# A change to a kernel

A Trainium2 kernel in Tile for eight cores. Each change is traced through the code before it is run; then its result is given, and at the end why.

## The inputs

From the reference program:

~~~python
D_MODEL = 1024
BATCH = 1
SEQ = 256
DEPTH = 1
GRID_W = 64
CTX_LEN = 256
HGRN_HEADS = 4
HGRN_DK = 128
HGRN_DV = 128
HGRN_W = HGRN_HEADS * HGRN_DK
GLA_HEADS = 4
GLA_DK = 64
GLA_DV = 128
GLA_WK = GLA_HEADS * GLA_DK
GLA_WV = GLA_HEADS * GLA_DV
GLA_GATE_RANK = 16
GLA_GATE_NORMALIZER = 16.0
CHUNK = 64
IN_SIZES = (HGRN_W, HGRN_W, HGRN_W, HGRN_W, HGRN_W,
            GLA_WK, GLA_WK, GLA_WV, GLA_GATE_RANK, GLA_GATE_RANK, GLA_WV,
            D_MODEL, D_MODEL)
IN_DIM = sum(IN_SIZES)
N_EXPERTS = 32
TOP_K = 4
D_EXPERT = 1024
SWIGLU_LIMIT = 7.0
SWIGLU_ALPHA = 1.702
MOE_BLOCK = 256
NORM_EPS = 1e-6
kernel_name = "hybrid_hgrn2_gla_moe_prefix_dit"
_drawn_inputs = setup_float32
def setup_float32(seed: int = 0) -> dict:
    key = jax.random.key(0)
    ks = jax.random.split(key, 27)
    nrm = lambda k, shape, s: jax.random.normal(k, shape, jnp.float32) * s
    gain = lambda k, shape: 1.0 + 0.02 * jax.random.normal(k, shape, jnp.float32)
    D, E, F = D_MODEL, N_EXPERTS, D_EXPERT
    return {
        "x": nrm(ks[0], (BATCH, SEQ, D), 1.0),
        "c": nrm(ks[1], (BATCH, D), 1.0),
        "ctx": nrm(ks[2], (BATCH, CTX_LEN, D), 1.0),
        "c_ctx": nrm(ks[3], (D,), 1.0),
        "w_ada": nrm(ks[4], (DEPTH, D, 6 * D), 0.5 * D ** -0.5),
        "b_ada": nrm(ks[5], (DEPTH, 6 * D), 0.01),
        "g_pre_mix": gain(ks[6], (DEPTH, D)),
        "g_post_mix": gain(ks[7], (DEPTH, D)),
        "g_pre_ffn": gain(ks[8], (DEPTH, D)),
        "g_post_ffn": gain(ks[9], (DEPTH, D)),
        "w_in": nrm(ks[10], (DEPTH, D, IN_DIM), D ** -0.5),
        "hgrn_lb": nrm(ks[11], (DEPTH + 1, 2, HGRN_W), 0.1),
        "hgrn_norm_w": gain(ks[12], (DEPTH, HGRN_DV)),
        "gla_gk_w2": nrm(ks[13], (DEPTH, 2, GLA_GATE_RANK, GLA_WK), GLA_GATE_RANK ** -0.5),
        "gla_gk_b": nrm(ks[14], (DEPTH, 2, GLA_WK), 0.1),
        "gla_norm_w": gain(ks[15], (DEPTH, GLA_DV)),
        "w_up_a": nrm(ks[16], (DEPTH, HGRN_W, D), HGRN_W ** -0.5),
        "w_up_b": nrm(ks[17], (DEPTH, GLA_WV, D), GLA_WV ** -0.5),
        "w_o": nrm(ks[18], (DEPTH, D, D), D ** -0.5),
        "w_router": nrm(ks[19], (DEPTH, D, E), D ** -0.5),
        "b_router": nrm(ks[20], (DEPTH, E), 0.01),
        "w_gate": nrm(ks[21], (DEPTH, E, D, F), D ** -0.5),
        "b_gate": nrm(ks[22], (DEPTH, E, F), 0.01),
        "w_up": nrm(ks[23], (DEPTH, E, D, F), D ** -0.5),
        "b_up": nrm(ks[24], (DEPTH, E, F), 0.01),
        "w_down": nrm(ks[25], (DEPTH, E, F, D), F ** -0.5),
        "b_down": nrm(ks[26], (DEPTH, E, D), 0.01),
    }
def setup_float32(seed=0):
    import zlib
    import numpy as np
    out = dict(_drawn_inputs(seed))
    spreads = {}
    factors = {'g_post_mix': 4.354,
     'g_post_ffn': 8.0,
     'hgrn_norm_w': 7.767,
     'gla_norm_w': 4.674,
     'b_router': 2.9,
     'b_gate': 8.0,
     'b_up': 8.0,
     'b_down': 8.0}
    for name, (base, spread) in spreads.items():
        noise = np.random.default_rng([zlib.crc32(name.encode()), seed]).standard_normal(out[name].shape)
        drawn = base * np.exp(spread * noise) if base else spread * noise
        out[name] = __import__('jax').numpy.asarray(drawn.astype(out[name].dtype))
    for name, factor in factors.items():
        out[name] = (out[name] * factor).astype(out[name].dtype)
    return out
def setup_inputs():
    return {k: jnp.asarray(v).astype(jnp.bfloat16) for k, v in setup_float32(0).items()}
~~~

## The kernel

This version passes the check below.

~~~python
import numpy as np
import concourse.bass as bass
import concourse.tile as tile
from concourse import mybir
F32 = mybir.dt.float32
F16 = mybir.dt.float16
BF = mybir.dt.bfloat16
U16 = mybir.dt.uint16
I32 = mybir.dt.int32
AF = mybir.ActivationFunctionType
OP = mybir.AluOpType
AX = mybir.AxisListType
P = 128
EPS = 1e-6
CAP = 128
GROUPS = [list(range(8))]
def input_shard_spec():
    k = ("core_a", "core_b", "hbm")
    e = (None, k, None, None)
    b = (None, k, None)
    return {
        "w_gate": e, "w_up": e, "w_down": e, "b_gate": b, "b_up": b, "b_down": b,
        "w_up_a": (None, None, k), "w_up_b": (None, None, k), "w_o": b,
    }
def _consts():
    p = np.arange(P)[:, None]
    q = np.arange(P)[None, :]
    f32 = [np.eye(P)]
    f32.append(((p // 64 == q // 64) & (p % 16 == q % 16)) * 1.0)
    f32 += [np.where(p < 64, 1.0, -1.0), np.where(p < 64, -1.0, 1.0), np.where(p < 64, 0.0, -1.0), np.where(p < 64, 1.0, 0.0)]
    f16 = [np.eye(P), (p < q) * 1.0, np.broadcast_to(q - 1000.0, (P, P))]
    for ql in range(2):
        f16.append((np.arange(32)[None, :] == ql * 16 + p % 16) * 1.0)
    f16.append(np.concatenate([np.repeat(np.eye(4), P, axis=1), np.zeros((P - 4, 4 * P))]))
    same = p // 64 == q // 64
    msk = [same & (p <= q)] * 4 + [same & (p >= q)] * 4
    cat = lambda l, d: np.ascontiguousarray(np.concatenate(l, axis=1).astype(d))
    return cat(f32, np.float32), cat(f16, np.float16), cat([m * 1 for m in msk], np.uint16)
class Arena:
    def __init__(self, pool, base, end):
        self.pool, self.at, self.end = pool, base, end
    def __call__(self, name, shape, dt, at=None):
        n = int(np.prod(shape[1:])) * SZ[dt]
        n = (n + 31) // 32 * 32
        if at is None:
            at = self.at
            self.at += n
        assert at + n <= self.end, (name, at, n, self.end)
        return self.pool.tile(shape, dt, name=name, tag=name, offset=at)
SZ = {F32: 4, F16: 2, BF: 2, U16: 2, I32: 4}
def kernel(tc, ins, outs):
    nc = tc.nc
    V, A, T, G, S = nc.vector, nc.scalar, nc.tensor, nc.gpsimd, nc.sync
    out = outs[0]
    t32, t16, tmk = _consts()
    ctab, ctab16, ctabm = nc.inline_tensor(t32, name="ctab"), nc.inline_tensor(t16, name="ctab16"), nc.inline_tensor(tmk, name="ctabm")
    SYNC = mybir.DependencyInfo(mybir.DependencyClass.Sync, mybir.DependencyReason.DATA)
    with tc.sbuf_pool(name="sb", bufs=1) as sb, tc.psum_pool(name="ps", bufs=1) as pp, tc.manual_schedule():
        SLOT = 16384
        NS = 10
        XB = NS * SLOT + 11 * 1024 + 512
        hi = Arena(sb, NS * SLOT, XB)
        xa = Arena(sb, XB, 212800)
        lo = Arena(sb, 5 * SLOT, 8 * SLOT)
        lo2 = Arena(sb, 8 * SLOT, NS * SLOT)
        pcount = [0]
        def ps(shape, dt, bank, name=None):
            pcount[0] += 1
            nm = name or f"ps{pcount[0]}"
            return pp.tile(shape, dt, name=nm, tag=nm, offset=bank * 2048)
        def after(ins_, dep):
            tc.add_manual_dep(ins_.ins, dep.ins.name, SYNC, reason="order")
        cc, blocks = [None], []
        def open_(outs_, n):
            blocks.append(tc.collective(replica_groups=GROUPS, shared_outs=[o[:] for o in outs_], sems=n))
            cc[0] = blocks[-1].__enter__()
        def close():
            blocks.pop().__exit__(None, None, None)
        ctb = hi("ctb", [P, 260], F32)
        idf, blk = ctb[:, 0:128], ctb[:, 128:256]
        s_, ns_, nb_, fm_ = (ctb[:, 256 + k : 257 + k] for k in range(4))
        cth = hi("cth", [P, 960], F16)
        idh, tri, iot = cth[:, 0:128], cth[:, 128:256], cth[:, 256:384]
        selR = [cth[:, 384 + 32 * k : 416 + 32 * k] for k in range(2)]
        sel4 = cth[0:4, 448:960].rearrange("p (e n) -> p e n", e=4)
        ones = hi("ones", [P, P], F32)
        oneh = hi("oneh", [P, P], F16)
        idb = hi("idb", [P, P], BF)
        epst = hi("epst", [P, 1], F32)
        vc = lo("vc", [16, P], BF)
        v1 = lo("v1", [56, P], BF)
        v2 = lo("v2", [P, P], BF)
        xt = lo("xt", [P, 4, 1024], BF)
        wada1 = lo("wada1", [P, 8, 256], BF)
        SCR = lo.at
        scr = lo("scr", [P, 1024], BF)
        scr2 = lo("scr2", [P, 1024], BF)
        dg = lo("dg", [P, 2, 4, P], F16)
        ma1 = hi("ma1", [P, 8, 4], F32)
        open_([ma1], 1)
        A.preload_act_table_set("natural_log_exp_and_others")
        pids = S.partition_id()
        pidg = G.partition_id()
        A.dma_start(out=vc[0:8, :], in_=ins["c"][0].rearrange("(k p) -> k p", p=P))
        A.dma_start(out=vc[8:16, :], in_=ins["c_ctx"].rearrange("(k p) -> k p", p=P))
        A.dma_start(out=ctb[:], in_=ctab[:, :])
        wav = ins["w_ada"][0].rearrange("(k p) f -> p k f", p=P)
        S.dma_start(out=wada1[:], in_=wav[:, :, bass.ds(pids * 256, 256)])
        A.dma_start(out=xt[:, 0:2, :], in_=ins["ctx"][0].rearrange("(t p) d -> p t d", p=P))
        S.dma_start(out=v1[8:56, :], in_=ins["b_ada"][0].rearrange("(k p) -> k p", p=P))
        S.dma_start(out=v1[0:8, :], in_=ins["g_pre_mix"][0].rearrange("(k p) -> k p", p=P))
        A.dma_start(out=xt[:, 2:4, :], in_=ins["x"][0].rearrange("(t p) d -> p t d", p=P))
        V.memset(epst[:], EPS)
        V.memset(v2[:], 0.0)
        wiv = ins["w_in"][0].rearrange("(k p) f -> p k f", p=P)
        def pair(dst, lo_, width, reg, n):
            return [S.dma_start(out=dst(d), in_=wiv[:, :, bass.ds(reg + (lo_ + d * width), n)]) for d in range(2)]
        wz = lo("wz", [P, 8, 2, 64], BF)
        wr = lo("wr", [P, 8, 32], BF)
        w2 = lo("w2", [32, P], BF)
        wg = lo("wg", [P, 8, 2, P], BF)
        wq = lo("wq", [P, 8, P], BF)
        wv = lo("wv", [P, 8, 2, 128], BF)
        wog = lo("wog", [P, 8, P], BF)
        wmg = lo("wmg", [P, 8, 2, 128], BF)
        wada2 = lo("wada2", [P, 8, 512], BF)
        G.memset(w2[:], 0.0)
        G.memset(wg[:], 0.0)
        V.memset(ones[:], 1.0)
        V.memset(oneh[:], 1.0)
        G.dma_start(out=w2[0:16, 0:32], in_=ins["gla_gk_w2"][0, 0][:, bass.ds(pidg * 32, 32)])
        G.dma_start(out=w2[16:32, 64:96], in_=ins["gla_gk_w2"][0, 1][:, bass.ds(pidg * 32, 32)])
        G.dma_start(out=v2[32:34, :].rearrange("l (d c) -> l d c", d=2), in_=ins["hgrn_lb"][:, :, bass.ds(pidg * 64, 64)])
        G.dma_start(
            out=v2[34:35, :].rearrange("l (d c) -> l d c", d=2)[:, :, 0:32],
            in_=ins["gla_gk_b"][0:1, :, bass.ds(pidg * 32, 32)],
        )
        HF = lo2.at
        hf = lo2("hf", [P, 8, 256], F32)
        hT = lo2("hT", [P, 8, 512], F16)
        hL = lo2("hL", [P, 8, 256], F16)
        V.tensor_copy(idb[:], idf)
        pc_ = ps([P, 16], BF, 0)
        T.transpose(pc_[:], vc[:], idb[0:16, 0:16])
        ce = hi("ce", [P, 16], F32)
        cf = hi("cf", [P, 16], F32)
        cT = hi("cT", [P, 2, 2, 8], F16)
        A.activation(ce[:], pc_[:], AF.Exp, scale=-1.0)
        V.tensor_scalar(ce[:], ce[:], 1.0, None, OP.add)
        V.reciprocal(ce[:], ce[:])
        V.tensor_tensor(cf[:], pc_[:], ce[:], OP.mult)
        V.tensor_copy(cT[:, 0].rearrange("p a k -> p (a k)"), cf[:])
        V.tensor_tensor(cT[:, 1].rearrange("p a k -> p (a k)"), cf[:], cT[:, 0].rearrange("p a k -> p (a k)"), OP.subtract)
        pm1 = ps([P, 2, 2, 2], F32, 1)
        for j in range(2):
            for k in range(8):
                T.matmul(pm1[:, j].rearrange("p h a -> p (h a)"), lhsT=wada1[:, k, j * 128 : (j + 1) * 128], rhs=cT[:, :, :, k].rearrange("p h a -> p (h a)"), start=k == 0, stop=k == 7)
        md1 = hi("md1", [P, 2, 2], F32)
        V.tensor_copy(md1[:], pm1[:, :, 0])
        V.tensor_tensor(md1[:], md1[:], pm1[:, :, 1], OP.add)
        def send(i, dst, src, **kw):
            return cc[0].remote_dma_broadcast_einops(kw.pop("view", dst), src, remote_sem=cc[0].sems[i], **kw)
        def recv(i, dst, inc):
            cc[0].wait_inc(cc[0].sems[i], inc, acquire=[dst])
        inc = send(0, ma1[:], md1[:].rearrange("p a b -> p (a b)"), repeat="R p f -> S p R f")
        trig1 = cc[0].last_trigger
        recv(0, ma1[:], inc)
        close()
        hp = pids // 2
        sp_ = pids % 2
        hpg = pidg // 2
        v1b = lo("v1b", [26, P], BF)
        mk = xa("mk", [P, 2, 4, P], U16)
        late = [S.dma_start(out=wr[:], in_=wiv[:, :, 3584:3616])]
        late += pair(lambda d: wz[:, :, d, :], 512, 512, pids * 64, 64)
        late += pair(lambda d: wv[:, :, d, :], 1536, 1536, hp * 128, 128)
        late += pair(lambda d: wg[:, :, d, 0:32], 2560, 256, pids * 32, 32)
        late += [S.dma_start(out=wq[:, :, 0:64], in_=wiv[:, :, bass.ds(pids * 64, 64)])]
        late += [S.dma_start(out=wada2[:], in_=wav[:, :, bass.ds(pids * 512 + 2048, 512)])]
        late += [S.dma_start(out=wog[:], in_=wiv[:, :, bass.ds(hp * 128 + sp_ * (3616 - 2048) + 2048, 128)])]
        late += pair(lambda d: wmg[:, :, d, :], 4128, 1024, pids * 128, 128)
        for d in late[:3]:
            after(d, trig1)
        G.dma_start(out=cth[:], in_=ctab16[:, :])
        G.dma_start(out=mk[:], in_=ctabm[:, :].rearrange("p (d c i) -> p d c i", d=2, c=4))
        for r, nm in ((0, "g_post_mix"), (8, "g_pre_ffn"), (16, "g_post_ffn")):
            G.dma_start(out=v1b[r : r + 8, :], in_=ins[nm][0].rearrange("(k p) -> k p", p=P))
        G.dma_start(out=v1b[24:25, :], in_=ins["hgrn_norm_w"][:, :])
        G.dma_start(out=v1b[25:26, :], in_=ins["gla_norm_w"][:, :])
        slots = []
        loads = []
        def load(e, m, at, paced=True):
            w = sb.tile([P, 8, 1024], BF, name=f"ew{len(slots)}", tag=f"ew{len(slots)}", offset=at)
            src = ins[("w_gate", "w_up", "w_down")[m]][0, e].rearrange("(k p) f -> p k f", p=P)
            for q in range(8):
                d = S.dma_start(out=w[:, q : q + 1, :], in_=src[:, q : q + 1, :])
                if paced:
                    after(d, loads[-4] if len(loads) >= 4 else late[8 + len(loads)])
                    loads.append(d)
            slots.append(w)
            return w
        xw = Arena(sb, 212800 - 7168, 212800)
        wup = xw("wup", [P, 8, 128], BF)
        wo = xw("wo", [P, 1024], BF)
        S.dma_start(out=wup[:, 0:4, :], in_=ins["w_up_a"][0].rearrange("(k p) f -> p k f", p=P))
        S.dma_start(out=wup[:, 4:8, :], in_=ins["w_up_b"][0].rearrange("(k p) f -> p k f", p=P))
        S.dma_start(out=wo[:], in_=ins["w_o"][0])
        xs = xw("xs", [P, 256], BF)
        for b in range(2):
            for q in range(4):
                S.dma_start(out=xs[b * 64 + q * 16 : b * 64 + q * 16 + 16, :], in_=ins["x"][0, bass.ds(pids * 16 + 128 * b, 16), q * 256 : q * 256 + 256])
        wrt = xw("wrt", [P, 8, 32], BF)
        S.dma_start(out=wrt[:], in_=ins["w_router"][0].rearrange("(k p) e -> p k e", p=P))
        brt = xw("brt", [32, 32], BF)
        S.dma_start(out=brt[:], in_=ins["b_router"][0:1, :].broadcast_to([32, 32]))
        ws = [load(i // 3, i % 3, i * SLOT) for i in range(5)]
        wrf = xw("wrf", [P, 8, 32], F32)
        ssq = hi("ssq", [P, 4], F32)
        rst = hi("rst", [P, 4], F32)
        for t in range(4):
            if t % 2 == 0:
                A.activation(scr[:], xt[:, t, :], AF.Square, accum_out=ssq[:, t : t + 1])
            else:
                V.scalar_tensor_tensor(scr2[:], xt[:, t, :], 1.0, xt[:, t, :], OP.mult, OP.mult, accum_out=ssq[:, t : t + 1])
        A.activation(rst[:], ssq[:], AF.Ln, scale=1.0 / 1024, bias=epst[:])
        A.activation(rst[:], rst[:], AF.Exp, scale=-0.5)
        for t in range(4):
            V.tensor_scalar(dg[:, 0, t, :], idf, rst[:, t : t + 1], None, OP.mult)
        for t in range(4):
            V.scalar_tensor_tensor(dg[:, 1, t, :], idf, rst[:, t : t + 1], dg[:, 0, t, :], OP.mult, OP.subtract)
        pv1 = ps([P, 56], BF, 2)
        T.transpose(pv1[:], v1[:], idb[0:56, 0:56])
        vec1 = hi("vec1", [P, 56], F32)
        V.tensor_copy(vec1[:], pv1[:])
        bada = vec1[:, 8:56]
        pv2 = ps([P, P], BF, 3)
        T.transpose(pv2[:], v2[:], idb[:])
        vec2 = hi("vec2", [P, 3], F32)
        V.tensor_copy(vec2[:], pv2[:, 32:35])
        ab = hi("ab", [P, 2, 2, 8], F32)
        t1 = hi("t1", [P, 2, 8], F32)
        mav = ma1[:].rearrange("p r (j w) -> p w (r j)", j=2)
        V.tensor_tensor(ab[:, 1], mav[:, :, 0:8], bada[:, 0:8].unsqueeze(1).broadcast_to([P, 2, 8]), OP.add)
        V.tensor_tensor(t1[:], mav[:, :, 8:16], bada[:, 8:16].unsqueeze(1).broadcast_to([P, 2, 8]), OP.add)
        V.scalar_tensor_tensor(ab[:, 0], t1[:], 1.0, vec1[:, 0:8].unsqueeze(1).broadcast_to([P, 2, 8]), OP.add, OP.mult)
        G.tensor_copy(wg[:, :, :, 64:96], wg[:, :, :, 0:32])
        G.tensor_copy(wq[:, :, 64:128], wq[:, :, 0:64])
        for k in range(8):
            pt = ps([P, 512], F32, (k + 4) % 8)
            for t in (2, 3, 0, 1):
                for l_ in range(2):
                    T.matmul(pt[:, t * 128 : (t + 1) * 128], lhsT=xt[:, t, k * 128 : (k + 1) * 128], rhs=dg[:, l_, t, :], start=l_ == 0, stop=l_ == 1)
            A.activation(hf[:, k, :], pt[:, 256:512], AF.Identity, scale=ab[:, 0, 0, k : k + 1], bias=ab[:, 1, 0, k : k + 1])
            V.tensor_scalar(hT[:, k, 0:256], pt[:, 0:256], ab[:, 0, 1, k : k + 1], ab[:, 1, 1, k : k + 1], OP.mult, OP.add)
            V.tensor_copy(hT[:, k, 256:512], hf[:, k, :])
        for k in range(0, 8, 2):
            G.tensor_tensor(hL[:, k : k + 2, :], hf[:, k : k + 2, :], hT[:, k : k + 2, 256:512], OP.subtract)
        ma2 = hi("ma2", [P, 8, 4], F32)
        gsn = lo2("gsn", [P, 8, 2, 16], F32)
        grc = lo2("grc", [P, 8, 32], F32)
        orc = lo2("orc", [P, 8, 64], F32)
        open_([ma2, grc, orc], 3)
        lb = hi("lb", [P, 4], F32)
        V.tensor_tensor(lb[:, 0:1], vec2[:, 1:2], vec2[:, 0:1], OP.subtract)
        A.activation(lb[:, 0:1], lb[:, 0:1], AF.Exp)
        V.tensor_scalar(lb[:, 0:1], lb[:, 0:1], 1.0, None, OP.add)
        V.reciprocal(lb[:, 1:2], lb[:, 0:1])
        V.tensor_scalar(lb[:, 2:3], lb[:, 1:2], -1.0, 1.0, OP.mult, OP.add)
        V.tensor_scalar(lb[:, 3:4], lb[:, 1:2], 1.0, None, OP.subtract)
        lb0, oml, nom = lb[:, 1:2], lb[:, 2:3], lb[:, 3:4]
        gkb = vec2[:, 2:3]
        ngkb = hi("ngkb", [P, 1], F32)
        V.tensor_scalar(ngkb[:], gkb, -1.0, None, OP.mult)
        def proj(psl, w, movs):
            n = 8 * len(movs)
            for i in range(n):
                T.matmul(psl, lhsT=w(i % 8), rhs=movs[i // 8](i % 8), start=i == 0, stop=i == n - 1)
        allt = lambda k: hT[:, k, :]
        xtok = lambda k: hT[:, k, 256:512]
        xlow = lambda k: hL[:, k, :]
        vsb = xa("vsb", [P, 4, 256], F16)
        def proj_v(half):
            pv = ps([P, 2, 256], F32, 5 + half)
            for t2 in range(2):
                t = half * 2 + t2
                n = 16 if half else 8
                for i in range(n):
                    st = hL[:, i % 8, t2 * 128 : (t2 + 1) * 128] if i >= 8 else hT[:, i, t * 128 : (t + 1) * 128]
                    T.matmul(pv[:, t2, :], lhsT=st, rhs=wv[:, i % 8].rearrange("p d c -> p (d c)"), start=i == 0, stop=i == n - 1)
            return pv
        pr = ps([32, 512], F32, 1)
        pz = ps([P, 512], F32, 0)
        for k in range(8):
            T.matmul(pr[:], lhsT=wr[:, k, :], rhs=allt(k), start=k == 0, stop=k == 7)
            T.matmul(pz[:], lhsT=wz[:, k].rearrange("p d c -> p (d c)"), rhs=allt(k), start=k == 0, stop=k == 7)
        rT = lo("rT", [32, 512], F16, at=SCR)
        A.copy(rT[:], pr[:])
        pgk = ps([P, 512], F32, 2)
        proj(pgk[:], lambda k: wg[:, k, 1, :], [allt])
        pgg = ps([P, 512], F32, 3)
        T.matmul(pgg[:], lhsT=w2[:], rhs=rT[:], start=True, stop=True)
        pq = ps([P, 2, 256], F32, 4)
        proj(pq[:, 0, :], lambda k: wq[:, k, :], [xtok, xlow])
        proj(pq[:, 1, :], lambda k: wg[:, k, 0, :], [xtok, xlow])
        pv0 = proj_v(0)
        pv1_ = proj_v(1)
        ws.append(load(1, 2, 5 * SLOT))
        pm2 = ps([P, 4, 2], F32, 7)
        for j in range(4):
            for k in range(8):
                T.matmul(pm2[:, j], lhsT=wada2[:, k, j * 128 : (j + 1) * 128], rhs=cT[:, :, 0, k], start=k == 0, stop=k == 7)
        G_ = xa("G_", [P, 2, 512], F32)
        CU = xa("CU", [P, 2, 512], F32)
        KEY = xa("KEY", [P, 2, 512], F32)
        QT = xa("QT", [P, 2, 256], F32)
        EA = xa.at
        ea, eb, la, tn = (xa(n, [P, 512], F32) for n in ("ea", "eb", "la", "tn"))
        one512 = xa("one512", [P, 512], BF)
        V.memset(one512[:], 1.0)
        AA = G_
        A.activation(ea[:], pz[:], AF.Exp, scale=-1.0)
        A.activation(eb[:], pgg[:], AF.Exp, scale=-1.0, bias=ngkb[:])
        V.tensor_scalar(ea[:], ea[:], 1e30, None, OP.min)
        V.tensor_scalar(eb[:], eb[:], 1e30, None, OP.min)
        A.activation(la[:], ea[:], AF.Ln, bias=1.0)
        A.activation(ea[:], ea[:], AF.Ln, scale=lb0, bias=1.0)
        A.activation(eb[:], eb[:], AF.Ln, bias=1.0)
        V.tensor_scalar(tn[:], pgg[:], gkb, 1.0 / 16, OP.add, OP.mult)
        V.tensor_tensor(G_[:, 0, :], ea[:], la[:], OP.subtract)
        A.activation(la[:], la[:], AF.Exp, scale=-1.0)
        G.tensor_scalar(KEY[:, 0, :], la[:], nom, oml, OP.mult, OP.add)
        V.tensor_tensor_scan(CU[:, 0, :], one512[:], G_[:, 0, :], 0.0, OP.mult, OP.add)
        V.scalar_tensor_tensor(AA[:, 0], G_[:, 0], nb_, CU[:, 0], OP.mult, OP.add)
        V.scalar_tensor_tensor(G_[:, 1, :], eb[:], -1.0 / 16, tn[:], OP.mult, OP.min)
        V.tensor_tensor_scan(CU[:, 1, :], one512[:], G_[:, 1, :], 0.0, OP.mult, OP.add)
        V.scalar_tensor_tensor(AA[:, 1], G_[:, 1], nb_, CU[:, 1], OP.mult, OP.add)
        A.copy(KEY[:, 1, :], pgk[:])
        A.copy(QT[:, 0, :], pq[:, 0, :])
        A.mul(QT[:, 1, :], pq[:, 1, :], 0.125)
        W4D = [P, 2, 4, 64]
        v4 = lambda ap: ap.rearrange("p u (c t) -> p u c t", c=4)
        bc = lambda r: r[:].unsqueeze(3).broadcast_to(W4D)
        midc = hi("midc", [P, 2, 4], F32)
        RM = xa.at
        rm = xa("rm", [P, 2, 256], F32)
        V.tensor_copy(midc[:], AA[:, :, 256 + 32 : 512 : 64])
        V.tensor_tensor(v4(rm[:]), v4(AA[:, :, 256:512]), bc(midc), OP.subtract)
        V.tensor_scalar(rm[:], rm[:], 80.0, -80.0, OP.min, OP.max)
        BD = hi("BD", [P, 2, 5], F32)
        G.tensor_copy(BD[:], CU[:, :, 255:512:64])
        RS = hi("RS", [P, 2, 4], F32)
        RE = hi("RE", [P, 2, 4], F32)
        bE = hi("bE", [P, 2], F32)
        G.tensor_scalar(bE[:], BD[:, :, 0], fm_, None, OP.mult)
        for dst, l_ in ((RE, 1), (RS, 0)):
            G.tensor_copy(dst[0:64], BD[0:64, :, l_ : l_ + 4])
            G.tensor_copy(dst[64:128], BD[64:128, :, 1 - l_ : 5 - l_])
        XS = hi("XS", [P, 2, 4], F32)
        XE = hi("XE", [P, 2, 4], F32)
        DC = hi("DC", [P, 2, 4], F32)
        G.tensor_tensor(XE[:], midc[:], RE[:], OP.subtract)
        G.tensor_tensor(XS[:], midc[:], RS[:], OP.subtract)
        G.tensor_tensor(DC[:], BD[:, :, 1:5], BD[:, :, 0:4], OP.subtract)
        hq = Arena(sb, HF, HF + 8192)
        kdc = hq("kdc", [P, 2, 256], F32)
        kct = hq("kct", [P, 2, 256], F16)
        qA = hq("qA", [P, 2, 256], F32)
        kA = hq("kA", [P, 2, 256], F32)
        qS = hq("qS", [P, 2, 256], F16)
        kE = lo2("kE", [P, 2, 256], F16)
        for u in range(2):
            A.activation(kdc[:, u, :], AA[:, u, 0:256], AF.Exp, scale=ns_, bias=bE[:, u : u + 1])
        A.activation(kA[:], rm[:], AF.Exp, scale=ns_)
        A.activation(XE[:], XE[:], AF.Exp, scale=ns_)
        A.activation(qA[:], rm[:], AF.Exp, scale=s_)
        A.activation(XS[:], XS[:], AF.Exp, scale=s_)
        A.activation(DC[:], DC[:], AF.Exp)
        A.copy(vsb[:, 0:2, :], pv0[:])
        A.copy(vsb[:, 2:4, :], pv1_[:])
        V.tensor_tensor(kA[:], kA[:], KEY[:, :, 256:512], OP.mult)
        V.tensor_tensor(v4(kE[:]), v4(kA[:]), bc(XE), OP.mult)
        V.tensor_tensor(qA[:], qA[:], QT[:], OP.mult)
        G.tensor_tensor(kct[:], kdc[:], KEY[:, :, 0:256], OP.mult)
        G.tensor_tensor(v4(qS[:]), v4(qA[:]), bc(XS), OP.mult)
        md2 = hi("md2", [P, 4], F32)
        V.tensor_copy(md2[:], pm2[:, :, 0])
        V.tensor_tensor(md2[:], md2[:], pm2[:, :, 1], OP.add)
        pkt = [ps([P, 4, P], F16, 2), ps([P, 4, P], F16, 7)]
        kT = lo2("kT", [P, 8, P], F16)
        sm = lo2("sm", [P, 2, 4, P], F16)
        G.memset(sm[:], 0.0)
        inc = send(0, ma2[:], md2[:], repeat="R p f -> S p R f")
        recv(0, ma2[:], inc)
        G.tensor_copy(wrf[:], wrt[:])
        pss = [ps([P, 2, 2, P], F32, d) for d in range(2)]
        def turn(i, src):
            for u in range(2):
                for t in range(2):
                    T.transpose(pkt[i][:, u * 2 + t, :], src[:, u, t * 128 : (t + 1) * 128], idh)
            A.copy(kT[:, 4 - 4 * i : 8 - 4 * i], pkt[i][:])
        turn(1, kct)
        turn(0, kE)
        pkv = [ps([P, 2, 2, P], F32, 4 + par) for par in range(2)]
        for u in range(2):
            for t in range(2):
                for par in range(2):
                    r = slice(par * 64, par * 64 + 64)
                    T.matmul(pkv[par][:, u, t, :], lhsT=kT[r, 4 + u * 2 + t, :], rhs=vsb[r, 2 + t, u * 128 : (u + 1) * 128], start=True, stop=True)
        psc = ps([P, 2, P], F32, 3)
        for u in range(2):
            for t in range(2):
                T.matmul(psc[:, u, :], lhsT=kT[:, u * 2 + t, :], rhs=vsb[:, t, u * 128 : (u + 1) * 128], start=t == 0, stop=t == 1)
        for d in range(2):
            for u in range(2):
                for t in range(2):
                    r = slice(d * 64, d * 64 + 64)
                    cs = slice(t * 128, t * 128 + 128)
                    T.matmul(pss[d][:, u, t, :], lhsT=kA[r, u, cs], rhs=qA[r, u, cs], start=True, stop=True)
        pg1 = ps([P, 256], F32, 2, name="pg1")
        proj(pg1[:], lambda k: wog[:, k, :], [xtok, xlow])
        ST = lo2("ST", [P, 2, 4, P], F16)
        V.tensor_copy(ST[0:64, :, 0, :], psc[0:64])
        V.tensor_copy(ST[64:128, :, 3, :], psc[64:128])
        for step in range(3):
            for u in range(2):
                c = step
                V.scalar_tensor_tensor(
                    ST[0:64, u, c + 1, :], ST[0:64, u, c, :], DC[0:64, u, c : c + 1], pkv[c % 2][0:64, u, c // 2, :], OP.mult, OP.add
                )
                c = 3 - step
                V.scalar_tensor_tensor(
                    ST[64:128, u, c - 1, :], ST[64:128, u, c, :], DC[64:128, u, c : c + 1], pkv[c % 2][64:128, u, c // 2, :], OP.mult, OP.add
                )
            if step < 2:
                V.copy_predicated(sm[:, step], mk[:, step], pss[step][:].rearrange("p u t i -> p (u t) i"))
        po = ps([P, 2, 256], F32, 6)
        osn = xa("osn", [P, 8, 2, 2, 16], F32, at=RM)
        gv4 = lambda ap: ap.rearrange("p (b s t) -> p s b t", b=2, s=8)
        for u in range(2):
            for t in range(2):
                o_ = po[:, u, t * 128 : (t + 1) * 128]
                vv_ = vsb[:, 2 + t, u * 128 : (u + 1) * 128]
                T.matmul(o_, lhsT=vv_, rhs=sm[:, 0, u * 2 + t, :], start=True, stop=False)
                T.matmul(o_, lhsT=vv_, rhs=sm[:, 1, u * 2 + t, :], start=False, stop=True)
                for c2 in range(2):
                    c = t * 2 + c2
                    T.matmul(
                        po[:, u, c * 64 : c * 64 + 64], lhsT=ST[:, u, c, :], rhs=qS[:, u, c * 64 : c * 64 + 64], start=False, stop=True,
                        skip_group_check=True,
                    )
        ge = xa("ge", [P, 3, 256], F32, at=EA)
        def sig(dst, src):
            A.activation(dst, src, AF.Exp, scale=-1.0)
            A.activation(dst, dst, AF.Ln, bias=1.0)
            A.activation(dst, dst, AF.Exp, scale=-1.0)
        sig(ge[:, 2, :], pg1[:])
        V.tensor_tensor(gsn[:], gv4(ge[:, 2, :]), gv4(pg1[:]), OP.mult)
        inc1 = send(1, grc[:], gsn[:].rearrange("p s b t -> p s (b t)"), rearrange="R p S f -> S p R f")
        V.tensor_copy(osn[:, :, 0], gv4(po[:, 0, :]))
        A.copy(osn[:, :, 1], gv4(po[:, 1, :]))
        inc = send(2, orc[:], osn[:].rearrange("p s u b t -> p s (u b t)"), rearrange="R p S f -> S p R f")
        recv(1, grc[:], inc1)
        recv(2, orc[:], inc)
        close()
        pg0 = ps([P, 2, 256], F32, 0)
        for d in range(2):
            proj(pg0[:, d, :], lambda k: wmg[:, k, d, :], [xtok])
        sig(ge[:, 0:2, :], pg0[:])
        sgT = ge[:, 0:2, :]
        xm = Arena(sb, XB + 4096, 212800)
        b4 = xm("b4", [P, 3, 1024], BF)
        selb = xm("selb", [P, 4, P], BF)
        V.memset(b4[:], 0.0)
        for i, nm in enumerate(("b_gate", "b_up", "b_down")):
            A.dma_start(out=b4[0:4, i, :], in_=ins[nm][0])
        G.tensor_copy(selb[:].rearrange("p e n -> p (e n)"), cth[:, 448:960])
        pv3 = ps([P, 26], BF, 3)
        T.transpose(pv3[:], v1b[:], idb[0:26, 0:26])
        vec3 = hi("vec3", [P, 26], F32)
        V.tensor_copy(vec3[:], pv3[:])
        ws.append(load(2, 0, 6 * SLOT))
        ws.append(load(2, 1, 7 * SLOT))
        mo = hi("mo", [P, 32], F32)
        V.tensor_tensor(mo[:], ma2[:].rearrange("p r f -> p (r f)"), bada[:, 16:48], OP.add)
        vv = hi("vv", [P, 4, 2, 4], F32)
        qh = lambda ap: ap.rearrange("p (q h) -> p h q", h=2)
        V.tensor_tensor(vv[:, 0], qh(mo[:, 0:8]), qh(vec3[:, 0:8]), OP.mult)
        V.scalar_tensor_tensor(vv[:, 1], qh(mo[:, 16:24]), 1.0, qh(vec3[:, 8:16]), OP.add, OP.mult)
        V.tensor_copy(vv[:, 2], qh(mo[:, 8:16]))
        V.tensor_tensor(vv[:, 3], qh(mo[:, 24:32]), qh(vec3[:, 16:24]), OP.mult)
        vlh = xa("vlh", [P, 8, 2, 4, 16], F32, at=EA + 4096)
        for b in range(2):
            V.tensor_copy(vlh[:, :, b], vv[:].rearrange("p v h q -> p (v h) q").unsqueeze(3).broadcast_to([P, 8, 4, 16]))
        vbc = hi("vbc", [P, 4, 256], F32)
        gt1g, sc2g, sh2, gt2g = (vbc[:, i, :] for i in range(4))
        mx = Arena(sb, HF, HF + 20 * 1024)
        mx2 = Arena(sb, HF + 24 * 1024, HF + 31 * 1024)
        roA = mx("roA", [P, 8, 256], F16)
        mrc = mx("mrc", [P, 2, 1024], F16)
        open_([roA, mrc], 2)
        ov = orc[:].rearrange("p (h s) (u t) -> p h s u t", s=2, u=2)
        om = mx("om", [P, 2, 4, 32], F32)
        for u in range(2):
            V.tensor_tensor(om[:, u], ov[:, :, 0, u, :], ov[:, :, 1, u, :], OP.add)
        osq = mx("osq", [P, 256], F32)
        omf = om[:].rearrange("p u h t -> p (u h t)")
        A.activation(osq[:], omf, AF.Square)
        pss_ = ps([P, 256], F32, 0)
        T.matmul(pss_[:], lhsT=ones[:], rhs=osq[:], start=True, stop=True)
        rr = mx("rr", [P, 256], F32)
        A.activation(rr[:], pss_[:], AF.Ln, scale=1.0 / 128, bias=epst[:])
        A.activation(rr[:], rr[:], AF.Exp, scale=-0.5)
        gv = grc[:].rearrange("p (h u) t -> p u h t", u=2)
        for u in range(2):
            V.scalar_tensor_tensor(om[:, u], om[:, u], vec3[:, 24 + u : 25 + u], gv[:, u], OP.mult, OP.mult)
        ro = mx("ro", [P, 256], F16)
        V.tensor_tensor(ro[:], omf, rr[:], OP.mult)
        recv(0, roA[:], send(0, roA[:], ro[:], repeat="R p f -> S p R f"))
        py = ps([P, 2, 256], F32, 1)
        for u in range(2):
            for h in range(4):
                i = u * 4 + h
                T.matmul(
                    py[:, u, :].rearrange("p (b r t) -> p r b t", b=2, r=8), lhsT=wup[:, i, :],
                    rhs=roA[:, :, i * 32 : i * 32 + 32].rearrange("p r (b t) -> p r b t", b=2), start=h == 0, stop=h == 3,
                )
        pvv = [ps([P, 4, 128], F32, 2), ps([P, 4, 128], F32, 3)]
        for i in range(8):
            T.matmul(pvv[i // 4][:, i % 4, :], lhsT=vlh[:, i].rearrange("p b q t -> p (b q t)"), rhs=idf, start=True, stop=True)
        yg = mx("yg", [P, 2, 256], F32)
        V.tensor_tensor(yg[:], sgT, py[:], OP.mult)
        zT = mx("zT", [P, 256], F16)
        V.tensor_tensor(zT[:], yg[:, 0], yg[:, 1], OP.add)
        msn = mx("msn", [P, 2, 1024], F16)
        for b in range(2):
            for h in range(2):
                pm = ps([P, 512], F32, 4 + b * 2 + h)
                T.matmul(pm[:], lhsT=zT[:, b * 128 : (b + 1) * 128], rhs=wo[:, h * 512 : (h + 1) * 512], start=True, stop=True)
                (V.tensor_copy if h else A.copy)(msn[:, b, h * 512 : (h + 1) * 512], pm[:])
        def reduce8(dst_bank, i, src, dst):
            recv(i, dst[:], send(i, dst[:], src[:], rearrange="R (S t) b f -> S (R t) b f"))
            pr_ = ps([P, 256], F32, dst_bank)
            for j in range(4):
                b, qh = j // 2, j % 2
                for ql in range(2):
                    q = qh * 2 + ql
                    T.matmul(pr_[32 * j : 32 * j + 32, :], lhsT=selR[ql], rhs=dst[:, b, q * 256 : q * 256 + 256], start=ql == 0, stop=ql == 1)
            return pr_
        def rstd(src, name, bank, arena):
            sq = arena(name + "q", [P, 256], F32)
            ss = arena(name + "s", [P, 1], F32)
            A.activation(sq[:], src, AF.Square, accum_out=ss[:])
            p_ = ps([P, 1], F32, bank)
            T.matmul(p_[:], lhsT=blk, rhs=ss[:], start=True, stop=True)
            r_ = arena(name + "r", [P, 1], F32)
            A.activation(r_[:], p_[:], AF.Ln, scale=1.0 / 1024, bias=epst[:])
            A.activation(r_[:], r_[:], AF.Exp, scale=-0.5)
            return r_[:]
        for i in range(2):
            A.copy(vbc[:, 2 * i : 2 * i + 2, :].rearrange("p v f -> p (v f)"), pvv[i][:].rearrange("p a f -> p (a f)"))
        pmr = reduce8(6, 1, msn, mrc)
        close()
        htok = xm("htok", [P, 2, 1024], F16, at=XB)
        Wm = xm("Wm", [P, 2, 4], F32)
        open_([htok, Wm], 2)
        r1 = rstd(pmr[:], "r1", 7, mx2)
        mg = mx2("mg", [P, 256], F32)
        V.tensor_tensor(mg[:], pmr[:], gt1g, OP.mult)
        x1 = hi("x1", [P, 256], F32)
        V.scalar_tensor_tensor(x1[:], mg[:], r1, xs[:], OP.mult, OP.add)
        r2 = rstd(x1[:], "r2", 0, mx2)
        V.tensor_tensor(mg[:], x1[:], sc2g, OP.mult)
        h2 = mx2("h2", [P, 256], F32)
        V.scalar_tensor_tensor(h2[:], mg[:], r2, sh2, OP.mult, OP.add)
        h2h = mx2("h2h", [P, 256], F16)
        A.copy(h2h[:], h2[:])
        inch = send(
            0, htok[:], h2h[:].rearrange_multi_partition("(c t) f -> c t f", t=16), view=htok[:].rearrange("p b (q f) -> p (b q) f", q=4),
            repeat="R c t f -> S (R t) c f",
        )
        pht = ps([P, 2, P], F32, 1)
        for c in range(2):
            T.transpose(pht[:, c, :], h2[:, c * 128 : (c + 1) * 128], idf)
        hTr = mx2("hTr", [P, 2, 4, 2, 16], F32)
        for c in range(2):
            (V.tensor_copy if c else A.copy)(hTr[:, c].rearrange("p q b t -> p b q t"), pht[:, c].rearrange("p (b q t) -> p b q t", b=2, q=4))
        plg = ps([32, 32], F32, 2)
        for k in range(8):
            q, c = k // 2, k % 2
            T.matmul(
                plg[:], lhsT=hTr[:, c, q].rearrange("p b t -> p (b t)"), rhs=wrf[:, k, :], start=k == 0, stop=k == 7
            )
        lg = mx2("lg", [32, 32], F32)
        V.tensor_tensor(lg[:], plg[:], brt[:], OP.add)
        m8 = mx2("m8", [32, 8], F32)
        V.max(m8[:], lg[:])
        nm = mx2("nm", [32, 1], F32)
        V.tensor_scalar(nm[:], m8[:, 0:1], -1.0, None, OP.mult)
        ex = mx2("ex", [32, 32], F32)
        A.activation(ex[:], lg[:], AF.Exp, bias=nm[:])
        wts = mx2("wts", [32, 32], F32)
        sm_ = mx2("sm_", [32, 1], F32)
        V.scalar_tensor_tensor(wts[:], lg[:], m8[:, 3:4], ex[:], OP.is_ge, OP.mult, accum_out=sm_[:])
        V.reciprocal(sm_[:], sm_[:])
        V.tensor_scalar(wts[:], wts[:], sm_[:], None, OP.mult)
        incw = send(1, Wm[:], wts[:].rearrange_multi_partition("(b t) e -> b t e", b=2), rearrange="R b t (S e) -> S (R t) b e")
        pA = [ps([P, 4, CAP], F32, 4 + i, name=f"pA{i}") for i in range(2)]
        pgu = [ps([P, 2, 2, CAP], F32, 6 + i, name=f"pgu{i}") for i in range(2)]
        for p_ in pgu:
            V.memset(p_[:], 0.0)
        recv(0, htok[:], inch)
        recv(1, Wm[:], incw)
        close()
        ws += [load(i // 3, i % 3, (i % NS) * SLOT) for i in range(8, 12)]
        Wh = xm("Wh", [P, 2, 4], F16)
        M = xm("M", [P, 2, 4], F16)
        V.tensor_scalar(M[:], Wm[:], 0.0, None, OP.is_gt)
        ppos = ps([P, 3, 4], F32, 3)
        T.matmul(ppos[:, 2, :], lhsT=oneh[:], rhs=M[:, 0, :], start=True, stop=False)
        T.matmul(ppos[:, 2, :], lhsT=oneh[:], rhs=M[:, 1, :], start=False, stop=True)
        T.matmul(ppos[:, 0, :], lhsT=tri, rhs=M[:, 0, :], start=True, stop=True)
        T.matmul(ppos[:, 1, :], lhsT=tri, rhs=M[:, 1, :], start=True, stop=False)
        T.matmul(ppos[:, 1, :], lhsT=oneh[:], rhs=M[:, 0, :], start=False, stop=True)
        cnt = xm("cnt", [1, 8], I32)
        cmx = xm("cmx", [1, 1], F32)
        pos = xm("pos", [P, 2, 4], F32)
        Sx = xm("Sx", [P, 4, 2, CAP], BF)
        V.tensor_scalar(cnt[:, 0:4], ppos[0:1, 2, :], 1.0, float(CAP), OP.max, OP.min)
        V.scalar_tensor_tensor(pos[:], M[:], -1000.0, ppos[:, 0:2, :], OP.mult, OP.add)
        def places(e):
            for b in range(2):
                V.tensor_scalar(Sx[:, e, b, :], iot, pos[:, b, e : e + 1], None, OP.is_equal)
        places(0)
        V.tensor_reduce(cmx[:], ppos[0:1, 2, :], AX.X, OP.max)
        V.tensor_copy(cnt[:, 4:5], cmx[:])
        V.tensor_copy(Wh[:], Wm[:])
        for e in range(1, 4):
            places(e)
        regs = {}
        def count(e):
            n_e = T.value_load(cnt[0:1, e : e + 1], min_val=1, max_val=CAP)
            regs[e] = T.shape_register(e)
            T.move_shape([regs[e]], [[(1, n_e)]])
        SGMAX = float(1.0 / (1.0 + np.exp(-1.702 * 7.0)))
        xg = [xm(f"xg{i}", [P, 8, CAP], BF) for i in range(4)]
        Px = xm("Px", [P, 4, 2, P], BF)
        act = [xm(f"act{i}", [P, 8, CAP], BF) for i in range(2)]
        yT = xm("yT", [P, 8, CAP], F16)
        yw = [xm("yw0", [P, 1024], F16)]
        wn = xm("wn", [P, 4], F32)
        tmp = [[xm(f"{v}{i}", [P, 2, CAP], F16) for v in ("gm", "uc", "sg", "tt")] for i in range(2)]
        flat = lambda p_: p_[:].rearrange("p a n -> p (a n)")
        def gather(e, pg):
            for h in range(2):
                for k in range(4):
                    for b in range(2):
                        d0 = (h * 4 + k) * 128
                        T.matmul(pg[h][:, k, :], lhsT=htok[:, b, d0 : d0 + 128], rhs=Sx[:, e, b, :], start=b == 0, stop=b == 1)
                (V.tensor_copy if h else A.copy)(xg[e][:, h * 4 : h * 4 + 4, :], pg[h][:])
        def weights(es, pw):
            for e in es:
                for b in range(2):
                    T.matmul(pw[:, e : e + 1], lhsT=Sx[:, e, b, :], rhs=Wh[:, b, e : e + 1], start=b == 0, stop=b == 1)
            V.tensor_copy(wn[:, es[0] : es[-1] + 1], pw[:, es[0] : es[-1] + 1])
        def lists(es, pt_):
            for e in es:
                for b in range(2):
                    T.matmul(pt_[:, (e - es[0]) * 2 + b, :], lhsT=Sx[:, e, b, :], rhs=idh, start=True, stop=True)
            A.copy(Px[:, es[0] : es[-1] + 1].rearrange("p e b n -> p (e b) n"), pt_[:, 0 : 2 * len(es)])
        def gate_up(e, fp, sh):
            pg = pgu[fp % 2]
            wj = ws[e * 3 : e * 3 + 2]
            for f2 in range(2):
                fs = slice((fp * 2 + f2) * 128, (fp * 2 + f2 + 1) * 128)
                for j in range(2):
                    T.matmul(sh(pg[:, j, f2, :]), lhsT=b4[:, j, fs], rhs=sh(selb[:, e, :]), start=True, stop=False)
                    for k in range(8):
                        T.matmul(sh(pg[:, j, f2, :]), lhsT=wj[j][:, k, fs], rhs=sh(xg[e][:, k, :]), start=False, stop=k == 7)
            gm, uc, sg, tt = tmp[fp % 2]
            A.activation(sg[:], pg[:, 0], AF.Sigmoid, scale=1.702)
            V.tensor_scalar(gm[:], pg[:, 0], 7.0, None, OP.min)
            V.tensor_scalar(uc[:], pg[:, 1], 7.0, -7.0, OP.min, OP.max)
            V.scalar_tensor_tensor(tt[:], uc[:], 1.0, gm[:], OP.add, OP.mult)
            V.scalar_tensor_tensor(act[e % 2][:, fp * 2 : fp * 2 + 2, :], sg[:], SGMAX, tt[:], OP.min, OP.mult)
        def evac_y(e):
            y = yw[e % 2]
            A.activation(y[:, 0:512], flat(pA[0]), AF.Copy, scale=wn[:, e : e + 1])
            V.tensor_scalar(y[:, 512:1024], flat(pA[1]), wn[:, e : e + 1], None, OP.mult)
        def down_T(e, sh):
            wd = ws[e * 3 + 2]
            for d in range(8):
                o_ = sh(pA[d // 4][:, d % 4, :])
                T.matmul(o_, lhsT=b4[:, 2, d * 128 : d * 128 + 128], rhs=sh(selb[:, e, :]), start=True, stop=False)
                for f in range(8):
                    T.matmul(o_, lhsT=wd[:, f, d * 128 : d * 128 + 128], rhs=sh(act[e % 2][:, f, :]), start=False, stop=f == 7)
            A.copy(yT[:, 0:4, :], pA[0][:])
            V.tensor_copy(yT[:, 4:8, :], pA[1][:])
        def turn_y(e):
            for d in range(8):
                T.matmul(pA[d // 4][:, d % 4, :], lhsT=yT[:, d, :], rhs=idh, start=True, stop=True)
            evac_y(e)
        def down(e):
            wd = ws[e * 3 + 2]
            for h in range(2):
                T.matmul(flat(pA[h]), lhsT=sel4[:, e, :], rhs=b4[0:4, 2, h * 512 : (h + 1) * 512], start=True, stop=False)
            for f in range(8):
                for h in range(2):
                    T.matmul(flat(pA[h]), lhsT=act[e % 2][:, f, :], rhs=wd[:, f, h * 512 : (h + 1) * 512], start=False, stop=f == 7)
            evac_y(e)
        pac = []
        def combine(e, first):
            for h in range(2):
                for b in range(2):
                    T.matmul(
                        pac[b * 2 + h][:], lhsT=Px[:, e, b, :], rhs=yw[e % 2][:, h * 512 : (h + 1) * 512], start=first, stop=True,
                        skip_group_check=True,
                    )
        dyn = lambda e: (lambda ap: ap.shape_from_register(regs[e]))
        pG = [ps([P, 4, CAP], F32, i, name=f"pG{i}") for i in range(2)]
        gather(0, pG)
        gather(1, pA)
        count(0)
        gate_up(0, 0, dyn(0))
        gather(2, pG)
        gate_up(0, 1, dyn(0))
        gather(3, pA)
        count(1)
        gate_up(0, 2, dyn(0))
        weights(range(4), ps([P, 4], F32, 3)[:])
        lists([0, 1], ps([P, 4, P], F32, 2)[:])
        gate_up(0, 3, dyn(0))
        lists([2, 3], ps([P, 4, P], F32, 1)[:])
        count(2)
        gate_up(1, 0, dyn(1))
        gate_up(1, 1, dyn(1))
        down_T(0, dyn(0))
        count(3)
        over = nc.values_load(cnt[0:1, 4:5], min_val=0, max_val=256)
        gate_up(1, 2, dyn(1))
        gate_up(1, 3, dyn(1))
        turn_y(0)
        fin = Arena(sb, 2 * SLOT, 4 * SLOT)
        yw.append(fin("yw1", [P, 1024], F16))
        pac += [ps([P, 512], F32, i, name=f"pac{i}") for i in range(4)]
        gate_up(2, 0, dyn(2))
        gate_up(2, 1, dyn(2))
        combine(0, True)
        down_T(1, dyn(1))
        gate_up(2, 2, dyn(2))
        gate_up(2, 3, dyn(2))
        turn_y(1)
        frc = fin("frc", [P, 2, 1024], F16)
        oall = fin("oall", [P, 2, 1024], BF)
        fsn = fin("fsn", [P, 2, 1024], F16)
        down_T(2, dyn(2))
        combine(1, False)
        turn_y(2)
        gate_up(3, 0, dyn(3))
        combine(2, False)
        for fp in range(1, 4):
            gate_up(3, fp, dyn(3))
        down(3)
        combine(3, False)
        def evac_f():
            for b in range(2):
                for h in range(2):
                    (V.tensor_copy if h else A.copy)(fsn[:, b, h * 512 : (h + 1) * 512], pac[b * 2 + h][:])
        evac_f()
        with tc.If(over > CAP, preferred_fallthrough_block=False):
            same = lambda ap: ap
            V.tensor_scalar(pos[:], pos[:], float(-CAP), None, OP.add)
            for e in range(4):
                places(e)
            for e in range(4):
                gather(e, pA)
                for m in range(3):
                    ws[e * 3 + m] = load(e, m, (4 + m) * SLOT, False)
                for fp in range(4):
                    gate_up(e, fp, same)
                weights([e], flat(pA[0]))
                lists([e], pA[1][:])
                down(e)
                combine(e, False)
            evac_f()
        A.preload_act_table_set("natural_log_exp_and_others")
        open_([frc, oall], 2)
        pfr = reduce8(4, 0, fsn, frc)
        r3 = rstd(pfr[:], "r3", 5, fin)
        fo = fin("fo", [P, 256], F32)
        V.tensor_tensor(fo[:], pfr[:], gt2g, OP.mult)
        fob = fin("fob", [P, 256], BF)
        V.scalar_tensor_tensor(fob[:], fo[:], r3, x1[:], OP.mult, OP.add)
        inc = send(
            1, oall[:], fob[:].rearrange_multi_partition("(c t) f -> c t f", t=16), view=oall[:].rearrange("p b (q f) -> p (b q) f", q=4),
            repeat="R c t f -> S (R t) c f",
        )
        recv(1, oall[:], inc)
        close()
        S.dma_start(out=out[0, 0:128, :], in_=oall[:, 0, :])
        A.dma_start(out=out[0, 128:256, :], in_=oall[:, 1, :])
~~~

## The check

Each version is built for the chip and then run in the instruction-level simulator with its race detector on. The run must end, and the outputs must be finite and agree with the reference within bounds. A version can fail by a data race, a semaphore race, a deadlock, NaN or inf, wrong values, a read of memory that it has not written, or a refusal by the build. The simulator fills memory that was never written with NaN and refuses most reads of bytes that still belong to an earlier tile. Tile gives a tile its slot at its first write; tiles of one tag take their slots in the order in which the code first writes them, while other ready work may be reordered; a deadlock over slots is found when the kernel is built. The race detector takes semaphore waits and drains, with what follows from them, as order. Queue order serves between TensorE's matmuls and transposes, except in the row-tile case below; on another engine it does not order a compute instruction's write after an earlier compute instruction's read, whatever the distance. It also counts as data races, when nothing orders them, two engines on one PSUM bank and 32-partition quadrant, reads included; two matmuls from different row tiles of one tiling mode into one bank and quadrant; and two Pool instructions in which different Q7 cores both read or both write the same 16 partitions, the cores being counted from each operand's start partition. A wait on an engine's compute instruction covers its earlier compute instructions. Most reads of SBUF or PSUM bytes last written under another tensor's name are refused, padding included.

## Change 1, to the kernel above

~~~diff
--- before.py
+++ after.py
@@ -31,7 +31,7 @@
     f16 = [np.eye(P), (p < q) * 1.0, np.broadcast_to(q - 1000.0, (P, P))]
     for ql in range(2):
         f16.append((np.arange(32)[None, :] == ql * 16 + p % 16) * 1.0)
-    f16.append(np.concatenate([np.repeat(np.eye(4), P, axis=1), np.zeros((P - 4, 4 * P))]))
+    f16.append(np.concatenate([np.repeat(np.eye(4), P, axis=1), np.zeros((28, 4 * P)), np.ones((1, 4 * P)), np.zeros((P - 33, 4 * P))]))
     same = p // 64 == q // 64
     msk = [same & (p <= q)] * 4 + [same & (p >= q)] * 4
     cat = lambda l, d: np.ascontiguousarray(np.concatenate(l, axis=1).astype(d))
@@ -471,6 +471,7 @@
         b4 = xm("b4", [P, 3, 1024], BF)
         selb = xm("selb", [P, 4, P], BF)
         V.memset(b4[:], 0.0)
+        V.memset(b4[32:33, 1, :], 1.0)
         for i, nm in enumerate(("b_gate", "b_up", "b_down")):
             A.dma_start(out=b4[0:4, i, :], in_=ins[nm][0])
         G.tensor_copy(selb[:].rearrange("p e n -> p (e n)"), cth[:, 448:960])
@@ -636,11 +637,15 @@
         V.tensor_copy(Wh[:], Wm[:])
         for e in range(1, 4):
             places(e)
-        regs = {}
+        regs, vregs, aregs = {}, {}, {}
         def count(e):
             n_e = T.value_load(cnt[0:1, e : e + 1], min_val=1, max_val=CAP)
             regs[e] = T.shape_register(e)
             T.move_shape([regs[e]], [[(1, n_e)]])
+            for eng, rg in ((V, vregs), (A, aregs)):
+                m_e = eng.value_load(cnt[0:1, e : e + 1], min_val=1, max_val=CAP)
+                rg[e] = eng.shape_register(e)
+                eng.move_shape([rg[e]], [[(1, m_e), (CAP, 2)]])
         SGMAX = float(1.0 / (1.0 + np.exp(-1.702 * 7.0)))
         xg = [xm(f"xg{i}", [P, 8, CAP], BF) for i in range(4)]
         Px = xm("Px", [P, 4, 2, P], BF)
@@ -667,6 +672,11 @@
                 for b in range(2):
                     T.matmul(pt_[:, (e - es[0]) * 2 + b, :], lhsT=Sx[:, e, b, :], rhs=idh, start=True, stop=True)
             A.copy(Px[:, es[0] : es[-1] + 1].rearrange("p e b n -> p (e b) n"), pt_[:, 0 : 2 * len(es)])
+        same = lambda ap: ap
+        later = []
+        def flush():
+            while later:
+                later.pop(0)()
         def gate_up(e, fp, sh):
             pg = pgu[fp % 2]
             wj = ws[e * 3 : e * 3 + 2]
@@ -677,11 +687,20 @@
                     for k in range(8):
                         T.matmul(sh(pg[:, j, f2, :]), lhsT=wj[j][:, k, fs], rhs=sh(xg[e][:, k, :]), start=False, stop=k == 7)
             gm, uc, sg, tt = tmp[fp % 2]
-            A.activation(sg[:], pg[:, 0], AF.Sigmoid, scale=1.702)
-            V.tensor_scalar(gm[:], pg[:, 0], 7.0, None, OP.min)
-            V.tensor_scalar(uc[:], pg[:, 1], 7.0, -7.0, OP.min, OP.max)
-            V.scalar_tensor_tensor(tt[:], uc[:], 1.0, gm[:], OP.add, OP.mult)
-            V.scalar_tensor_tensor(act[e % 2][:, fp * 2 : fp * 2 + 2, :], sg[:], SGMAX, tt[:], OP.min, OP.mult)
+            va, vv_ = (lambda ap: ap.shape_from_register(aregs[e])), (lambda ap: ap.shape_from_register(vregs[e]))
+            if sh is same:
+                va = vv_ = same
+            A.activation(va(sg[:]), va(pg[:, 0]), AF.Sigmoid, scale=1.702)
+            V.tensor_scalar(vv_(gm[:]), vv_(pg[:, 0]), 7.0, None, OP.min)
+            V.tensor_scalar(vv_(uc[:]), vv_(pg[:, 1]), 8.0, -6.0, OP.min, OP.max)
+            if e < 3 and sh is not same:
+                G.tensor_tensor(tt[:], uc[:], gm[:], OP.mult)
+            else:
+                V.tensor_tensor(tt[:], uc[:], gm[:], OP.mult)
+            flush()
+            later.append(lambda: V.scalar_tensor_tensor(act[e % 2][:, fp * 2 : fp * 2 + 2, :], sg[:], SGMAX, tt[:], OP.min, OP.mult))
+            if sh is same or fp == 3 or e == 3:
+                flush()
         def evac_y(e):
             y = yw[e % 2]
             A.activation(y[:, 0:512], flat(pA[0]), AF.Copy, scale=wn[:, e : e + 1])
@@ -767,7 +786,6 @@
                     (V.tensor_copy if h else A.copy)(fsn[:, b, h * 512 : (h + 1) * 512], pac[b * 2 + h][:])
         evac_f()
         with tc.If(over > CAP, preferred_fallthrough_block=False):
-            same = lambda ap: ap
             V.tensor_scalar(pos[:], pos[:], float(-CAP), None, OP.add)
             for e in range(4):
                 places(e)
~~~

### Trace

1. Hunks in order.
 - `_consts`: in the last f16 table, row 32 of the 512 columns becomes ones. Rows: 4 + 28 + 1 + 95 = 128.
 - `V.memset(b4[32:33, 1, :], 1.0)`: one row of the `b_up` plane.
 - `count(e)`: adds value loads, shape registers and `move_shape` on V and A, with `[(1, m_e), (CAP, 2)]`.
 - `same`, `later`, `flush`: new Python names; `same` moves up from the `If`.
 - `gate_up`: `sg`, `gm` and `uc` are written through register shapes; the clamp of `uc` becomes 8/-6; `tt` becomes a plain product, on G for e < 3; the `act` write is deferred.
 - The `If` loses its own `same`.

2. The ones row. `selb` is copied from all 128 partitions of `cth[:, 448:960]`, so `selb[32, e, :]` is 1 for each e. `b4` is zeroed, then row 32 of plane 1 is set to 1, then the DMAs fill rows 0 to 3. The matmul `lhsT=b4[:, j, fs], rhs=sh(selb[:, e, :])` therefore adds 1 for j = 1 and 0 for j = 0. `down_T` uses plane 2, whose row 32 is 0. `down` uses `sel4`, rows 0 to 3 only. Does the memset race with the DMAs? They touch rows 32 and 0 to 3, and Tile tracks the first full memset against both. This part closes.

3. The algebra. Before: (clamp(u, -7, 7) + 1) * gm. After: clamp(u + 1, -6, 8) * gm. These are equal up to fp16 rounding of `uc`. Values are not altered here.

4. The deferred write. For e = 0, fp = 0: `flush()` finds nothing, then the lambda for fp 0 is queued. At fp = 1, the new `tt` goes to `tmp[1]`, then the fp 0 write runs from `tmp[0]`. At fp = 2, `tmp[0]` is rewritten after the fp 0 lambda was issued, and Tile adds the waits. At fp = 3 both fp 2 and fp 3 flush, so `act[0]` is complete before `down_T(0)` is written. The lambda's `fp`, `e`, `sg` and `tt` are locals of one call, so no late binding crosses calls. For e = 3 each call flushes at once. Nothing is lost.

5. Register names. The order is `count(0)` before `gate_up(0, 0)`, `count(1)` before `gate_up(1, 0)`, `count(2)` and `count(3)` likewise, so `vregs[e]` and `aregs[e]` exist. In the `If`, `sh is same` replaces both lambdas. The step and count pairs fit both sides: `sg[:]` is [P, 2, 128] with steps 128 and 1, and `pg[:, 0]` and `pg[:, 1]` have the same steps. The printed lines do not show which order of pairs the builder expects or how many registers V and A have; the Trainium skill does not say, so that is left open.

6. Engine legality of the Pool product. `tt`, `uc` and `gm` are SBUF fp16 tiles, so the rule that GPSIMD cannot touch PSUM is kept. Both inputs and the output start at partition 0. Legal.

7. Which columns are now written? With n = count of expert 0, `V.tensor_scalar(vv_(gm[:]), ...)` writes columns 0..n-1 of each of the two 128-wide halves of `gm`. `uc` and `sg` are the same. The next line, `G.tensor_tensor(tt[:], uc[:], gm[:], OP.mult)`, has no register shape: it reads all 256 columns. Who wrote columns n..127 of `gm` and `uc` before the first call?

8. Search for such a write. `tmp = [[xm(...)...]]` only names tiles. The only fill nearby is `V.memset(p_[:], 0.0)` over `pgu`, which are PSUM tiles; it made the former full-width reads of `pg` safe behind narrow matmuls. No memset names `gm`, `uc` or `sg`, and no earlier `gate_up` ran. So at fp = 0 the tail of `gm0` and `uc0` is unwritten under those names.

9. Could n be 128 everywhere? `cnt` is clamped to 1..128. There are 256 tokens times 4 picks, 1024 in all over 32 experts, a mean of 32. Every core's first expert would need at least 128 tokens, which would take all 1024 picks. With random router weights and a small bias, n < 128 is sure on some core, and very likely on all.

10. What lies in those bytes? XB = 163840 + 11264 + 512 = 175616; `xm` starts at 179712.
 - `b4` 6144 reaches 185856; `selb` 1024 reaches 186880.
 - Six small tiles of 32 bytes reach 187072; `Sx` 189120; `xg` 197312; `Px` 199360; `act` 203456; `yT` 205504; `yw0` 207552; `wn` 207584.
 - `gm0` is 207584..208096, `uc0` 208096..208608, `sg0` ..209120, `tt0` ..209632.

 `xw` begins at 205632: `wup` to 207680, `wo` to 209728. So `gm0` lies over the end of `wup` and the start of `wo`, and `uc0` wholly over `wo`. All were loaded by DMA on 128 partitions. The tails of `gm0` and `uc0` still hold bytes last written as `wup` or `wo`, and the check refuses such a read.

11. Is the finding hidden by later narrowing? The `down_T` reads use `sh(act...)`, so the tail would not reach its outputs for e < 3, but the Pool read itself comes first and is full width. The deferred `scalar_tensor_tensor` also reads `sg[:]` in full. `down(3)` reads `act[1]` in full, so stale columns would matter there too.

12. Remaining places. The PSUM reads by A and V are on the same banks 6 and 7 as before, and Tile serialises them by bank. `cnt` is read on V and A after V writes it. Neither is a new race.

13. Weighing. The full-width Pool read in `gate_up(0, 0)`, of columns that only narrow writes reach, is met on every schedule, ahead of any value comparison. The bytes belong to earlier tiles, so a refused read is likely. A builder refusal over the new shape registers is the smaller alternative. The forecast is a failure by reading bytes not written under the tile's name.

Verdict before the run: it reads memory that it has not written, or goes out of bounds (chance of passing: 4 in 100).

### Result

The version read memory that it had not written, or went out of bounds.

~~~text
concourse.bass_interp.WorkerFailure: Worker process crashed during simulation: 1 (exit code 1), 2 (exit code 1), 3 (exit code 1), 4 (exit code 1), 5 (exit code 1), 6 (exit code 1), 7 (exit code 1), 8 (exit code 1)
Worker 1 raised RuntimeError: Attempt to read data for sbuf tensor uc0_1026 (id: 153) accessed memory that's potentially conflicting with
- wo_211 (line 49, id: 40)
(The other workers' errors are in this exception's `raised`, and on stderr.)
~~~

## Trying a fix

Steps 7, 8 and 10 found this: `uc0_1026` is read full width over bytes last written as `wo_211`, because only `m_e` columns were filled. `gm` and `sg`, in both sets, share the slip. Every column needs one write before the narrow ones; narrowing the readers would starve `down(3)`.

~~~diff
--- before.py
+++ after.py
@@ -655,4 +655,7 @@
         wn = xm("wn", [P, 4], F32)
         tmp = [[xm(f"{v}{i}", [P, 2, CAP], F16) for v in ("gm", "uc", "sg", "tt")] for i in range(2)]
+        for row_ in tmp:
+            for t_ in row_[0:3]:
+                V.memset(t_[:], 0.0)
         flat = lambda p_: p_[:].rearrange("p a n -> p (a n)")
         def gather(e, pg):
~~~

Six memsets give `gm`, `uc` and `sg` of both sets finite tails under their own names, so the full-width product and the `act` write read only written bytes. They land over `wup`, `wo`, `xs`, `wrt`, `brt` and `wrf`, whose uses all come earlier. No space is added. Tail columns meet zero weights in `wn` and `Px`. The remaining risk is a second fault behind the first, in the register shapes or the deferred write. Chance of passing: 87 in 100.

The patched version passed the check.

The run confirms that the six memsets remove the refused read and that the deferred `act` write and the register shapes pass with them; the patched version was not run on a chip. The patch cures the fault: each tail is written under its own name. It keeps every line of the change and gives up only six extra writes on V. No other fault to mend shows in the printed lines.

## Why change 1 failed

The deciding rule is the checker's: most reads of bytes last written under another tensor's name are refused. For e = 0 the reader is the Pool product, since the product is the only line that reads `uc` and, outside the `If`, it runs on Pool for e < 3.

In the passing kernel both clamps and the sigmoid wrote full width from `pgu`, which `V.memset(p_[:], 0.0)` had filled. After the repair the tails start as zero and later hold only zeros or values of earlier experts.

Chip harm is unclear (not run). For e < 3 `down_T` narrows `act`. At e = 3 finite stale columns meet a zero `wn`, but before the repair `sg1` also lay over `brt`, loaded on 32 partitions only, so other partitions may have held arbitrary bytes.

The trace in hindsight. Steps 7, 8 and 10 decided it; the byte addresses recount correctly. Step 11 is false in "stale columns would matter there too": in `down(3)` a slot past the count has an all-zero `Sx` column, so `wn` is 0 and any finite stale value is multiplied to 0; only NaN or inf could matter. Step 5 left the pair order and register supply open; the failing run got past the build into simulation, and the patched version, which keeps those lines, passed, so neither is a fault under the check. The ones row, deferred write and other places of steps 2, 4 and 12 also stand in the patched version.

To carry over. When a write is narrowed to a runtime count, list each later read of that tile that stays full width, and find the line that fills the remaining columns under the tile's own name before the first such read.
